# A change to a kernel

A Trainium2 kernel in raw Bass. Each change is traced through the code before it is run; then its result is given, and at the end why.

## The inputs

From the reference program:

~~~python
D_MODEL = 1024
BATCH = 1
SEQ = 256
DEPTH = 2
N_MIXERS = 2
N_META = 16
GRID_W = 64
NA_KH = 8
NA_KW = 16
NA_HEADS = 16
NA_HEAD_DIM = D_MODEL // NA_HEADS
DA_HEADS = 8
DA_HEAD_DIM = D_MODEL // (2 * DA_HEADS)
T5_BUCKETS = 32
T5_MAX_DIST = 128
Q_BLOCK = 128
D_FF = int(math.ceil(8 * D_MODEL / 3 / 128)) * 128
FFN_RES = 0.5
RMS_EPS = 1e-6
N_A_LAYERS = (DEPTH + 1) // 2
N_B_LAYERS = DEPTH // 2
DEPTH_2 = 1
MIX_WIDTH = D_MODEL
ATT_HEADS = 8
ATT_HEAD_DIM = 64
ATT_W = ATT_HEADS * ATT_HEAD_DIM
ROPE_DIM = ATT_HEAD_DIM // 4
ROPE_THETA = 500000.0
MOBA_BLOCK = 256
MOBA_TOPK = 3
Q_BLOCK_2 = 64
MLSTM_HEADS = 4
MLSTM_QK_DIM = 64
MLSTM_V_DIM = 128
ML_QK_W = MLSTM_HEADS * MLSTM_QK_DIM
ML_V_W = MLSTM_HEADS * MLSTM_V_DIM
MLSTM_CHUNK = 64
D_FF_2 = 4 * D_MODEL
EPS = 1e-6
IN_SPLITS = (ATT_W, ATT_W, ATT_W, ML_QK_W, ML_QK_W, ML_V_W, ML_V_W, MLSTM_HEADS, MLSTM_HEADS)
IN_WIDTH = 3 * ATT_W + 2 * ML_QK_W + 2 * ML_V_W + 2 * MLSTM_HEADS
_drawn_inputs = setup_inputs
def setup_inputs(seed=0):
    out = dict(first_inputs(seed))
    for name, value in second_inputs(seed + 1).items():
        if name != "x":
            out[name + "_2"] = value
    return out
def setup_inputs(seed=0):
    import zlib
    import numpy as np
    out = dict(_drawn_inputs(seed))
    spreads = {}
    factors = {'da_subln_g': 3.53,
     'g_mix_pre_2': 3.539,
     'b_igate_2': 64.0,
     'g_mlstm_out_2': 74.02,
     'g_mix_post_2': 16.738,
     'g_mlp_pre_2': 54.027,
     'g_mlp_post_2': 80.216}
    for name, (base, spread) in spreads.items():
        noise = np.random.default_rng([zlib.crc32(name.encode()), seed]).standard_normal(out[name].shape)
        drawn = base * np.exp(spread * noise) if base else spread * noise
        out[name] = __import__('jax').numpy.asarray(drawn.astype(out[name].dtype))
    for name, factor in factors.items():
        out[name] = (out[name] * factor).astype(out[name].dtype)
    return out
~~~

## The kernel

This version passes the check below. Parts that the changes do not touch are left out, as marked.

~~~python
import math
from contextlib import ExitStack
import numpy as np
import concourse.bass as bass
from concourse import mybir
ALU = mybir.AluOpType
ACT = mybir.ActivationFunctionType
AX_X = mybir.AxisListType.X
F32 = mybir.dt.float32
F32R = mybir.dt.float32r
I32 = mybir.dt.int32
P = 128
D = 1024
DC = D // P
NX = 256
NM = 16
NT = NX + NM
# ... lines 18 to 22 left out
GRID_W, GRID_H, NA_KH, NA_KW = 64, 4, 8, 16
# ... lines 24 to 35 left out
G_NA_BQKV = 96
G_NA_BO = 120
# ... lines 38 to 42 left out
G_SUBLN = 164
# ... lines 44 to 49 left out
NA, DA, MIX, MLP = 1, 4, 6, 7
# ... lines 51 to 69 left out
PHASES = phases()
# ... lines 71 to 87 left out
def program(nc, A, out):
    with ExitStack() as ctx:
        def sem(name):
            return ctx.enter_context(nc.semaphore(name))
        start = (nc.sbuf_base + 63) // 64 * 64
        cursor = [start]
        def sb(name, shape, dt=F32, at=None):
            cur = cursor if at is None else at
            t = nc.alloc_sbuf_tensor_at(name, shape, dt, offset=cur[0])
            cur[0] += (4 * int(np.prod(shape[1:])) + 63) // 64 * 64
            return t
# ... lines 99 to 109 left out
        z_at = cursor[0] - 8 * NT * 4
# ... lines 111 to 117 left out
        ident = sb("ident", [P, P])
# ... lines 119 to 122 left out
        row_recip = sb("row_recip", [P, 32])
        neg_max = sb("neg_max", [P, 32])
# ... lines 125 to 147 left out
        na_probs = sb("na_probs", [P, 16, NT], F32, c)
        c = [sq_at]
        gathered = sb("gathered", [P, 2, 2, P], F32, c)
# ... lines 151 to 161 left out
        assert c[0] <= z_at
        c = [end]
        line = sb("line", [8, 2 * NT - 1 - NM], F32, c)
        assert c[0] <= nc.sbuf_usable_end
        c = [region]
        proj = sb("proj", [P, 24, NT], F32, c)
        v_rows = sb("v_rows", [P, 2, D], F32, c)
# ... lines 169 to 172 left out
        v_blocks = sb("v_blocks", [P, 2, 512], F32, c)
        assert c[0] <= bias_at
        c = [y_at]
        o_rows = sb("o_rows", [P, 2, D], F32, c)
        c = [z_at]
        logits = sb("logits", [P, 2, NT], F32, c)
# ... lines 179 to 184 stand in the diff
        da_bias = sb("da_bias", [P, 8, 2, NT], F32, c)
        c = [bias_at]
        causal = sb("causal", [P, NX], F32, c)
        causal_t = sb("causal_t", [P, NX], F32, c)
# ... lines 189 to 212 left out
        acc = ctx.enter_context(nc.psum_tensor("acc", [P, 2, 2, 512], F32))
        aux = ctx.enter_context(nc.psum_tensor("aux", [P, 4, 512], F32))
        acc_flat = acc[:, :, :, :].rearrange("p a b n -> p (a b) n")
# ... lines 216 to 263 left out
        for k, tag in ((NA, "na"), (DA, "da"), (MIX, "mix")):
            mixers[k] = {n: sem(f"{tag}_{n}") for n in (
                "proj", "v_turned", "vm_turned", "v_copied", "v_copied_act", "vm_copied", "scores", "logits", "probs", "turned",
                "turned_copied", "turned_rest", "pv", "evicted", "stats", "weighted", "mixed", "o_step", "o_turned", "sd")}
        meta_scores = sem("meta_scores")
        meta_step = sem("meta_step")
        meta_exp = sem("meta_exp")
        meta_turn = sem("meta_turn")
        meta_copied = sem("meta_copied")
        meta_pv = sem("meta_pv")
# ... lines 274 to 279 stand in the diff
        rope_sin = sem("rope_sin")
        rope_mm = sem("rope_mm")
        rope_done = sem("rope_done")
        rope_cos = sem("rope_cos")
# ... lines 284 to 301 left out
        def source(phase_index, i, j):
            k, second = divmod(phase_index, 2)
            k0, nk = parts_of(phase_index)[j]
            if k in (NA, DA, MIX):
                first = {NA: A["na_w_qkv"][0], DA: A["da_w_qkv"][0], MIX: A["w_in_2"][0]}[k]
                last = {NA: A["na_w_o"][0], DA: A["da_w_o"][0], MIX: A["w_out_2"][0]}[k]
                if second:
                    return rows(last)[:, :, bass.ds(i * 4 * CW + j * CW, CW)]
                return rows(first)[:, :, bass.ds(i * -1024 + (2048 + j * CW), CW)]
# ... lines 311 to 314 left out
            layer, half = divmod([0, 2, 3, 5].index(k), 2)
            if second:
                return rows(A["ffn_w_down"][layer, half])[:, k0:k0 + nk, bass.ds(i * CW, CW)]
            w = A["ffn_w_up" if j % 2 else "ffn_w_gate"][layer, half]
            return rows(w)[:, :, bass.ds(i * 2 * CW + (j // 2) * CW, CW)]
# ... lines 320 to 327 stand in the diff
                                      na_bias[:, hd, t, ::-1], 64 * hd, 64, 2, True, o))
            else:
                for hd in range(8):
                    for t in range(2):
                        q = slice(64 * (hd % 2), 64 * (hd % 2) + 64)
                        w = P * (t + 1)
                        o = acc_flat[:, t, 64 * hd:64 * hd + 64]
                        units.append((proj[q, hd // 2, P * t:P * t + P], proj[q, 4 + hd // 2, 0:w], w,
                                      causal[:, NX - w:NX], 64 * hd, 64, t + 1, False, o))
            return units
        def da_unit(u):
            t, hd, half = u // 16, u // 2 % 8, u % 2
            q = slice(64 * half, 64 * half + 64)
            return proj[q, hd, P * t:P * t + P], proj[q, 8 + hd, 0:NT], da_bias[:, hd, t, ::-1]
# ... lines 342 to 344 left out
        def wait(eng, s, value):
            if isinstance(value, int) and value <= 0:
                return
            eng.wait_ge(s, value)
# ... lines 349 to 389 left out
            def between(n, panel):
                if n == 1:
                    if panel == 0:
                        sp.wait_ge(band_full, 16)
                        for t in range(2):
                            sp.dma_start(na_bias[:, :, t, 0:NM],
                                         band_dram[:, BANDS - NM:BANDS].partition_broadcast(P)).then_inc(bias_full, 16)
                    diagonals_in(panel)
                if n == 5:
                    if panel == 0:
                        sp.wait_ge(line_full, 16)
                        sp.wait_ge(h_ready, DC * (NA + 2))
                    if panel < 8:
                        da_bias_in(panel)
                if n == 11 and panel == 0:
                    sp.wait_ge(h_ready, DC * (DA + 2))
                    for dst, src in ((causal[:, :], A["causal"]), (causal_t[:, :], A["causal_t"]),
                                     (rotate[:, :], A["rotate"]), (pick[:, :], A["pick"]), (freq[:, :], A["freq"]),
                                     (pos_i[:, :], A["positions_2"][0].partition_broadcast(P)),
                                     (tail[:, :, :], rows(A["w_in_2"][0])[:, :, 3072:3080])):
                        sp.dma_start(dst, src).then_inc(mix_full, 16)
# ... lines 411 to 444 left out
        def _(pe):
# ... lines 446 to 511 left out
            def keep_warm(bank, count):
                for _ in range(count):
                    nc.tensor.matmul(bank[:, 0:P], ones[:, :], ones[:, :], start=True, stop=True)
# ... lines 515 to 548 left out
            def attention(k, between=None):
# ... lines 550 to 552 left out
                for step in range(n + 2):
# ... lines 554 to 563 left out
                    if step < n:
                        u = step
                        q, kk, w, bias, v0, vw, nb, rest, o = units[u]
                        wait(pe, s["logits"], u - 1)
                        keep_warm(aux[:, u % 2, 3 * P:], 1)
                        nc.tensor.matmul(aux[:, u % 2, 0:w], q, kk, start=True, stop=True).then_inc(s["scores"], 1)
                    if 1 <= step <= n:
                        u = step - 1
                        q, kk, w, bias, v0, vw, nb, rest, o = units[u]
                        pe.wait_ge(s["probs"], u + 1)
                        wait(pe, s["turned_copied"], u - 1)
                        if rest:
                            wait(pe, s["turned_rest"], u - 1)
                        bank = aux[:, 2 + u % 2, :]
                        for b in range(nb):
                            tr = nc.tensor.transpose(bank[:, P * b:P * b + P], probs[:, u % 2, P * b:P * b + P], ident[:, :])
                        if rest:
                            tr = nc.tensor.transpose(bank[0:NM, 2 * P:3 * P], probs[:, u % 2, NX:NT], ident[:, :])
                        tr.then_inc(s["turned"], 1)
                    if step >= 2:
                        u = step - 2
                        q, kk, w, bias, v0, vw, nb, rest, o = units[u]
                        pe.wait_ge(s["turned_copied"], u + 1)
                        if rest:
                            pe.wait_ge(s["turned_rest"], u + 1)
                        for b in range(nb):
                            mm = nc.tensor.matmul(o, turned[:, u % 2, P * b:P * b + P], v_rows[:, b, v0:v0 + vw],
                                                  start=b == 0, stop=b == nb - 1 and not rest)
                        if rest:
                            mm = nc.tensor.matmul(o, turned[0:NM, u % 2, 2 * P:3 * P], v_meta[:, v0:v0 + vw],
                                                  start=False, stop=True)
                        mm.then_inc(s["pv"], 1)
# ... lines 596 to 643 stand in the diff
                    if step == 0:
                        pe.wait_ge(s["vm_copied"], 1)
# ... lines 646 to 655 stand in the diff
                        o = acc_flat[:, idx % 4, 0:P]
                        v0 = P * (idx % 8)
                        pe.wait_ge(s["turned_copied"], idx + 1)
                        pe.wait_ge(s["turned_rest"], idx + 1)
                        wait(pe, s["evicted"], idx - 3)
                        for b in range(2):
                            nc.tensor.matmul(o, turned[:, idx % 2, P * b:P * b + P], v_rows[:, b, v0:v0 + P],
                                             start=b == 0, stop=False)
                        nc.tensor.matmul(o, turned[0:NM, idx % 2, 2 * P:3 * P], v_meta[:, v0:v0 + P],
                                         start=False, stop=True).then_inc(s["pv"], 1)
                    if 2 <= step < 18:
                        idx = step - 2
                        if idx == 0:
                            pe.wait_ge(s["v_copied_act"], 2)
                        pe.wait_ge(s["mixed"], idx + 1)
                        wait(pe, s["turned_copied"], idx - 1)
                        wait(pe, s["turned_rest"], idx - 1)
                        bank = aux[:, 2 + idx % 2, :]
                        for b in range(2):
                            nc.tensor.transpose(bank[:, P * b:P * b + P], da_mix[:, idx % 2, P * b:P * b + P], ident[:, :])
                        nc.tensor.transpose(bank[0:NM, 2 * P:3 * P], da_mix[:, idx % 2, NX:NT], ident[:, :])\
                            .then_inc(s["turned"], 1)
            def turn_heads(k, meta):
# ... lines 679 to 682 left out
                for c in range(8):
# ... lines 684 to 694 left out
                    for t in range(2):
                        tr = nc.tensor.transpose(aux[:, c % 4, P * t:P * t + P], o_rows[:, t, P * c:P * c + P], ident[:, :])
# ... lines 697 to 703 left out
            for c in range(DC):
                wait(pe, h_ready, c - 2)
                bank = aux[:, c % 3, :]
# ... lines 707 to 717 left out
            def gates():
                pe.wait_ge(tail_step, 1)
                for c in range(DC):
                    mm = product(aux[0:36, 2, 0:NX], tail_hi[:, c, :], tail_lo[:, c, :],
                                 x_hi[:, c, 0:NX], x_lo[:, c, 0:NX], c == 0, c == DC - 1)
                mm.then_inc(gates_mm, 1)
# ... lines 724 to 726 left out
            def rope_part(step):
# ... lines 728 to 731 left out
                if step in (2, 5, 9):
                    m = 1 + step // 4
                    pe.wait_ge(rope_done, 2 * m)
                    rotate_chunk(m, acc_flat[:, 2, :])
                    rotate_chunk(4 + m, acc_flat[:, 3, :])
# ... lines 737 to 739 left out
            for k in range(8):
                _, _, _, tokens, tokens_out = SUBS[k]
                from_x(2 * k, SPLIT_IN[k], tokens, 2 * k,
                       (lambda j: turn_values(k, j)) if k in (NA, DA, MIX) else None)
# ... lines 744 to 770 stand in the diff
                if k == DA:
                    da_attention()
                    turn_heads(k, False)
                if k == MIX:
                    s = mixers[k]
                    pe.wait_ge(s["v_copied"], 2)
                    keep_warm(aux[:, 0, :], 8)
# ... lines 778 to 780 left out
                    cols = acc_flat[:, 3, :]
                    for t in range(2):
                        nc.tensor.transpose(cols[:, 4 * t:4 * t + 4], gate[6][:, P * t:P * t + P], ident[0:4, 0:4])
                        tr = nc.tensor.transpose(cols[:, 8 + 4 * t:12 + 4 * t], gate[10][:, P * t:P * t + P], ident[0:4, 0:4])
                    tr.then_inc(cols_turned, 1)
                    pe.wait_ge(s["v_copied_act"], 2)
                    for step in range(5):
                        if step < 4:
                            hd = step
                            wait(pe, ml_w, hd - 1)
# ... lines 791 to 836 left out
        def _(act):
# ... lines 838 to 904 left out
            def output_steps(n, k):
                tokens = SUBS[k][4]
                groups_of = PHASES[n].panels // PHASES[n].groups
                def step(i, j):
# ... lines 909 to 911 left out
                    if (local + 1) % groups_of == 0:
                        g = local // groups_of
                        act.wait_ge(panel_used, PHASES[n].p0 + local + 1)
                        bias = [gains[:, b:b + 1] for b in range(G_NA_BO + 2 * g, G_NA_BO + 2 * g + 2)] if k == NA else None
# ... lines 916 to 920 left out
            def attention(k, between=None):
                s = mixers[k]
                units = attention_units(k)
                n = len(units)
                for u in range(n + 1):
                    if between is not None:
                        between(u)
                    if u < n:
                        w = units[u][2]
                        act.wait_ge(s["logits"], u + 1)
                        wait(act, s["turned"], u - 1)
                        nc.scalar.activation(probs[:, u % 2, 0:w], logits[:, u % 2, 0:w], ACT.Exp, scale=-1.0,
                                             bias=neg_max[:, u:u + 1], accum_out=row_sums[:, u:u + 1])\
                            .then_inc(s["probs"], 1)
                    if u >= 1 and units[u - 1][7]:
                        v = u - 1
                        act.wait_ge(s["turned_copied"], v + 1)
                        wait(act, s["pv"], v - 1)
                        nc.scalar.activation(turned[0:NM, v % 2, 2 * P:3 * P], aux[0:NM, 2 + v % 2, 2 * P:3 * P],
                                             ACT.Copy).then_inc(s["turned_rest"], 1)
            def na_attention(between):
                s = mixers[NA]
                for u in range(32):
                    between(u)
# ... lines 945 to 951 stand in the diff
            def da_attention():
                s = mixers[DA]
                def evict(idx):
                    t, hd = divmod(idx, 8)
                    act.wait_ge(s["pv"], idx + 1)
                    wait(act, s["stats"], idx - 7)
                    squares = sq[:, :, :, :].rearrange("p a b n -> p (a b n)")
                    nc.scalar.activation(squares[:, P * (idx % 8):P * (idx % 8) + P], acc_flat[:, idx % 4, 0:P],
                                         ACT.Square, accum_out=stat[:, 0, idx:idx + 1]).then_inc(s["stats"], 1)
                    nc.scalar.activation(o_rows[:, t, P * hd:P * hd + P], acc_flat[:, idx % 4, 0:P], ACT.Copy)\
                        .then_inc(s["evicted"], 1)
                for step in range(16 + 4):
                    if step < 16:
                        for u in (2 * step, 2 * step + 1):
                            act.wait_ge(s["logits"], u + 1)
                            if u % 2 == 0:
                                wait(act, s["mixed"], step - 1)
                            nc.scalar.activation(da_probs[:, u % 4, :], logits[:, u % 2, :], ACT.Exp, scale=-1.0,
                                                 bias=neg_max[:, u:u + 1], accum_out=row_sums[:, u:u + 1])\
                                .then_inc(s["probs"], 1)
                    if 2 <= step < 18:
                        idx = step - 2
                        act.wait_ge(s["turned_copied"], idx + 1)
                        wait(act, s["pv"], idx - 1)
# ... lines 976 to 1026 left out
            for k in range(8):
# ... lines 1028 to 1030 left out
                if k in (NA, DA, MIX):
                    s = mixers[k]
                    def step(i, j):
# ... lines 1034 to 1041 left out
                        if k == NA:
                            a = i * 4 + (ph.a0 + j)
                            act.wait_ge(acc_free, a + 1)
                            for m in range(2):
                                col = (2 - i) * 8 + 2 * j + m
                                ins = nc.scalar.activation(
                                    proj[:, col, :], z[:, j % 2, 0, m, :], ACT.Identity,
                                    bias=gains[:, G_NA_BQKV + col:G_NA_BQKV + col + 1])
                            ins.then_inc(s["proj"], 1)
# ... lines 1051 to 1057 stand in the diff
                        split_ahead(n, 2, 3)
                        for c in range(8):
                            act.wait_ge(s["o_turned"], c + 1)
                            nc.scalar.activation(x_hi[:, c, :], aux[:, c % 4, 0:NT], ACT.Copy).then_inc(x_hi_ready, 1)
                        act.wait_ge(lam_step, 2)
                        nc.scalar.activation(lam[:, 2:4], lam[:, 0:2], ACT.Exp).then_inc(lam_exp, 1)
                    if k == DA:
                        da_attention()
                        nc.scalar.activation(stat[:, 1, :], stat[:, 0, :], ACT.Sqrt, bias=eps[:, 0:1],
                                             scale=1.0 / P).then_inc(s["sd"], 1)
                        for c in range(8):
                            act.wait_ge(s["o_turned"], c + 1)
                            nc.scalar.activation(x_hi[:, c, 0:NX], aux[:, c % 4, 0:NX], ACT.Copy,
                                                 scale=gains[:, G_SUBLN:G_SUBLN + 1]).then_inc(x_hi_ready, 1)
                    if k == MIX:
                        for hd in range(4):
                            act.wait_ge(ml_logw, hd + 1)
                            act.wait_ge(cols_copied, 2)
                            wait(act, ml_w, hd - 1)
                            nc.scalar.activation(ex[:, hd % 2, 0:NX], ex[:, hd % 2, 0:NX], ACT.Exp,
                                                 bias=r_col[:, 0, hd:hd + 1])
                            nc.scalar.activation(ex[:, hd % 2, NX:3 * P], ex[:, hd % 2, NX:3 * P], ACT.Exp,
                                                 bias=r_col[:, 1, hd:hd + 1]).then_inc(ml_exp, 1)
                        attention(k)
                        act.wait_ge(ml_norm, 5)
                        nc.scalar.activation(stat[:, 1, 0:8], stat[:, 0, 0:8], ACT.Sqrt, bias=eps[:, 0:1],
                                             scale=1.0 / P).then_inc(s["sd"], 1)
# ... lines 1085 to 1125 left out
        def _(dve):
# ... lines 1127 to 1204 left out
            def output_steps(n, k):
# ... lines 1206 to 1208 left out
                def step(i, j):
                    local = 4 * i + j
                    p = ph.p0 + local
                    if (local + 1) % groups_of == 0:
                        g = local // groups_of
                        dve.wait_ge(sq_ready, 4 * (2 * k + 1) + g + 1)
                        if k == NA:
                            for m in range(2):
                                b = G_NA_BO + 2 * g + m
                                ins = nc.vector.tensor_scalar(y[:, 2 * g + m, 0:tokens], acc[:, g % 2, m, 0:tokens],
# ... lines 1219 to 1233 left out
            def attention(k, between=None):
                s = mixers[k]
                units = attention_units(k)
                n = len(units)
                for u in range(n + 1):
                    if between is not None:
                        between(u)
                    if u < n:
                        q, kk, w, bias, v0, vw, nb, rest, o = units[u]
                        dve.wait_ge(s["scores"], u + 1)
                        wait(dve, s["probs"], u - 1)
                        nc.vector.tensor_tensor_reduce(
                            out=logits[:, u % 2, 0:w], in0=aux[:, u % 2, 0:w], in1=bias, scale=-1.0,
                            scalar=3e38, op0=ALU.add, op1=ALU.min, accum_out=neg_max[:, u:u + 1])\
                            .then_inc(s["logits"], 1)
                    if u >= 1:
                        v = u - 1
                        nb = units[v][6]
                        dve.wait_ge(s["turned"], v + 1)
                        wait(dve, s["pv"], v - 1)
                        nc.vector.tensor_copy(turned[:, v % 2, 0:nb * P], aux[:, 2 + v % 2, 0:nb * P])\
                            .then_inc(s["turned_copied"], 1)
# ... lines 1256 to 1277 stand in the diff
                    u = 2 * idx
                    if part == 0:
                        dve.wait_ge(s["probs"], u + 2)
                        nc.vector.reciprocal(row_recip[:, u:u + 2], row_sums[:, u:u + 2]).then_inc(s["weighted"], 1)
                    else:
                        dve.wait_ge(s["weighted"], 3 * idx + 1)
                        nc.vector.tensor_tensor(row_recip[:, u + 1:u + 2], row_recip[:, u + 1:u + 2], lam[:, 5:6],
                                                ALU.mult).then_inc(s["weighted"], 1)
                def second_half(idx):
# ... lines 1287 to 1289 left out
                    nc.vector.tensor_scalar(second, second, row_recip[:, u + 1:u + 2], None, ALU.mult)\
                        .then_inc(s["weighted"], 1)
                def mix(idx):
                    u = 2 * idx
                    dve.wait_ge(s["weighted"], 3 * idx + 3)
                    wait(dve, s["turned"], idx - 1)
                    nc.vector.scalar_tensor_tensor(
                        out=da_mix[:, idx % 2, :], in0=da_probs[:, u % 4, :], scalar=row_recip[:, u:u + 1],
                        in1=da_probs[:, (u + 1) % 4, :], op0=ALU.mult, op1=ALU.subtract).then_inc(s["mixed"], 1)
                def negated_logits(u):
                    q, kk, bias = da_unit(u)
                    dve.wait_ge(s["scores"], u + 1)
                    wait(dve, s["probs"], u - 1)
                    nc.vector.tensor_tensor_reduce(
                        out=logits[:, u % 2, :], in0=aux[:, u % 2, 0:NT], in1=bias, scale=-1.0,
                        scalar=3e38, op0=ALU.add, op1=ALU.min, accum_out=neg_max[:, u:u + 1])\
                        .then_inc(s["logits"], 1)
                for step in range(16 + 2):
# ... lines 1308 to 1314 left out
                    if step >= 2:
                        idx = step - 2
                        dve.wait_ge(s["turned"], idx + 1)
                        wait(dve, s["pv"], idx - 1)
                        nc.vector.tensor_copy(turned[:, idx % 2, 0:2 * P], aux[:, 2 + idx % 2, 0:2 * P])\
                            .then_inc(s["turned_copied"], 1)
                    if 1 <= step < 17:
                        mix(step - 1)
            def evict_rows(k, first, tiles=(0, 1)):
# ... lines 1324 to 1335 stand in the diff
                        rec[:, t, :].unsqueeze(2).broadcast_to([P, 8, 64]), ALU.mult).then_inc(s["evicted"], 1)
            def mix_part(i, j):
                if (i, j) == (0, 2):
                    dve.wait_ge(mix_full, 16 * 7)
                    nc.vector.tensor_copy(angle[:, :], pos_i[:, :]).then_inc(rope_step, 1)
                    dve.wait_ge(rope_step, 1)
                    nc.vector.tensor_scalar(angle[:, :], angle[:, :], freq[:, 0:1], None, ALU.mult).then_inc(rope_step, 1)
                    dve.wait_ge(rope_step, 2)
                    magic = 1.5 * 2.0 ** 23
                    nc.vector.tensor_scalar(turns[:, :], angle[:, :], 1.0 / (2 * math.pi), magic, ALU.mult, ALU.add)\
# ... lines 1346 to 1352 left out
                    for nn, cc in enumerate((c1, c2, c3)):
                        nc.vector.scalar_tensor_tensor(out=angle[:, :], in0=turns[:, :], scalar=-cc, in1=angle[:, :],
                                                       op0=ALU.mult, op1=ALU.add).then_inc(rope_turns, 1)
# ... lines 1356 to 1359 left out
                    nc.vector.scalar_tensor_tensor(out=turns[:, :], in0=angle[:, :], scalar=-1.0, in1=angle[:, :],
                                                   op0=ALU.mult, op1=ALU.min).then_inc(rope_turns, 1)
# ... lines 1362 to 1445 left out
            for k in range(8):
# ... lines 1447 to 1449 left out
                if k in (NA, DA, MIX):
# ... lines 1451 to 1468 left out
                    if k == NA:
# ... lines 1470 to 1473 left out
                        def meta_part(u):
                            if u == 4:
                                dve.wait_ge(meta_scores, 1)
                                for odd in range(2):
                                    ins = nc.vector.tensor_tensor(
# ... lines 1479 to 1481 left out
                                ins.then_inc(meta_step, 1)
# ... lines 1483 to 1494 left out
                            if u == 11:
                                dve.wait_ge(meta_step, 4)
                                nc.vector.tensor_tensor(mp, mp, wide(2), ALU.mult).then_inc(meta_step, 1)
                            if u == 14:
# ... lines 1499 to 1506 stand in the diff
                                nc.vector.tensor_copy(o_meta[:, 512:D], acc_flat[0:NM, 3, :]).then_inc(meta_copied, 1)
                        na_attention(meta_part)
                        evict_rows(k, 8)
# ... lines 1510 to 1516 left out
                        nc.vector.tensor_scalar(lam[:, 5:6], lam[:, 4:5], LAMBDA_INIT, None, ALU.add).then_inc(lam_exp, 1)
# ... lines 1518 to 1667 left out
        def _(pool):
            def add_squares(event, tokens):
                for pair in range(1, 3 if event % 2 else 4):
                    pool.wait_ge(sq_ready, 4 * event + pair + 1)
                    wait(pool, sq_added, additions(event) + pair - 1)
                    nc.gpsimd.tensor_tensor(sq_sum[:, :, 0:tokens], sq_sum[:, :, 0:tokens],
                                            sq[:, pair % 2, :, 0:tokens], ALU.add).then_inc(sq_added, 1)
            def add_branch(k, tokens):
                for c in range(0, DC, 2 if k == MLP else 1):
                    pool.wait_ge(scaled_ready, DC * k + c + 1)
                    nc.gpsimd.tensor_tensor(h[:, c, 0:tokens], h[:, c, 0:tokens], scaled[:, c % 4, 0:tokens], ALU.add)\
                        .then_inc(h_ready, 1)
            for k in range(8):
                add_squares(2 * k, SUBS[k][3])
                if k == NA:
                    nc.gpsimd.memset(v_blocks[:, :, :], 0.0).then_inc(blocks_zeroed, 1)
                    pool.wait_ge(bias_full, 16 * (1 + 64 + 2))
                    for hd in range(16):
                        for t in range(2):
                            b = na_bias[:, hd, t, NM:NT].rearrange("p (y x) -> p y x", y=4)
                            nc.gpsimd.tensor_tensor(b, b, na_mask[:, :].unsqueeze(1).broadcast_to([P, 4, GRID_W]),
# ... lines 1689 to 1695 stand in the diff
                if k == MIX:
                    pool.wait_ge(mix_full, 16 * 7)
                    nc.gpsimd.memset(tail_hi[:, :, :].bitcast(F32), 0.0)
                    nc.gpsimd.memset(tail_lo[:, :, :].bitcast(F32), 0.0).then_inc(tail_hi_ready, 1)
# ... lines 1700 to 1708 left out
                    for m in range(4):
                        for c in (m, 4 + m):
                            nc.gpsimd.tensor_tensor(cosined[:, c, :], proj[:, c, 0:NX], cosine[:, :], ALU.mult)\
# ... lines 1712 to 1721 left out
def shape_constants():
# ... lines 1723 to 1725 left out
    first = np.clip(col - NA_KW // 2, 0, GRID_W - NA_KW)
# ... lines 1727 to 1737 left out
    for hd in range(4):
# ... lines 1739 to 1751 left out
def kernel(**inputs):
# ... lines 1753 to 1758 left out
    A = {name: nc.dram_tensor(f"in_{name}", a.shape, mybir.dt.from_np(a.dtype), kind="ExternalInput").ap()
# ... lines 1760 to 1764 left out
~~~

## The check

Each version is built for the chip and then run in the instruction-level simulator with its race detector on. The run must end, and the outputs must be finite and agree with the reference within bounds. A version can fail by a data race, a semaphore race, a deadlock, NaN or inf, wrong values, a read of memory that it has not written, or a refusal by the build. The simulator fills memory that was never written with NaN and refuses most reads of bytes that still belong to an earlier tile. The race detector takes semaphore waits and drains, with what follows from them, as order. Queue order serves between TensorE's matmuls and transposes, except in the row-tile case below; on another engine it does not order a compute instruction's write after an earlier compute instruction's read, whatever the distance. It also counts as data races, when nothing orders them, two engines on one PSUM bank and 32-partition quadrant, reads included; two matmuls from different row tiles of one tiling mode into one bank and quadrant; and two Pool instructions in which different Q7 cores both read or both write the same 16 partitions, the cores being counted from each operand's start partition. A wait on an engine's compute instruction covers its earlier compute instructions. Most reads of SBUF or PSUM bytes last written under another tensor's name are refused, padding included.

## Change 1, to the kernel above

~~~diff
--- before.py
+++ after.py
@@ -179,6 +179,10 @@
         probs = sb("probs", [P, 2, NT], F32, c)
         turned = sb("turned", [P, 2, 3 * P], F32, c)
         assert c[0] <= z_at + 8 * NT * 4
+        c = [z_at + 2 * NT * 4]
+        turned_pair = sb("turned_pair", [P, 2, 4 * P], F32, c)
+        turned_meta = sb("turned_meta", [P, 2, P], F32, c)
+        assert c[0] <= z_at + 8 * NT * 4
         c = [bias_at]
         na_bias = sb("na_bias", [P, 16, 2, NT], F32, c)
         c = [bias_at]
@@ -274,6 +278,9 @@
         blocks_zeroed = sem("blocks_zeroed")
         blocks_full = sem("blocks_full")
         meta_gathered = sem("meta_gathered")
+        keys_turned = sem("keys_turned")
+        keys_copied = sem("keys_copied")
+        blocks_added = sem("blocks_added")
         tail_step = sem("tail_step")
         tail_hi_ready = sem("tail_hi_ready")
         rope_step = sem("rope_step")
@@ -320,8 +327,8 @@
         def attention_units(k):
             units = []
             if k == NA:
-                for hd in range(16):
-                    for t in range(2):
+                for u in range(32):
+                        t, hd = u // 2 % 2, u // 4 * 2 + u % 2
                         q = slice(64 * (hd % 2), 64 * (hd % 2) + 64)
                         o = acc_flat[:, 2 * t + hd // 8, 64 * (hd % 8):64 * (hd % 8) + 64]
                         units.append((proj[q, hd // 2, P * t:P * t + P], proj[q, 8 + hd // 2, 0:NT], NT,
@@ -596,48 +603,60 @@
             def na_attention(between):
                 s = mixers[NA]
                 units = attention_units(NA)
-                n = len(units)
-                for step in range(n + 3):
-                    between(step)
+                def keys_turn(g):
+                    pe.wait_ge(meta_gathered, 16 * g + 16)
+                    for t in range(2):
+                        tr = nc.tensor.transpose(aux[:, t, 3 * P:4 * P], gathered[:, g, t, :], ident[:, :])
+                    tr.then_inc(keys_turned, 1)
+                def blocks_add(g):
+                    pe.wait_ge(keys_copied, g + 1)
+                    pe.wait_ge(blocks_full, 16 * 16)
+                    for t in range(2):
+                        mm = nc.tensor.matmul(acc_flat[:, 2 * t + g, :], turned_meta[:, t, :], v_blocks[:, g, :],
+                                              start=False, stop=True)
+                    mm.then_inc(blocks_added, 1)
+                for step in range(16 + 3):
                     if step == 0:
                         pe.wait_ge(s["vm_copied"], 1)
+                        pe.wait_ge(s["proj"], 9)
+                    if step == 1:
+                        pe.wait_ge(s["v_copied_act"], 2)
                     if step == 2:
-                        pe.wait_ge(s["v_copied_act"], 2)
-                    if step in (0, 2):
-                        pe.wait_ge(s["proj"], 9 if step == 0 else 12)
-                    if step < n:
-                        u = step
-                        q, kk, w, bias, v0, vw, nb, rest, o = units[u]
-                        wait(pe, s["logits"], u - 1)
-                        if step < 4:
-                            keep_warm(aux[:, u % 2, 3 * P:], 2)
-                        nc.tensor.matmul(aux[:, u % 2, 0:w], q, kk, start=True, stop=True).then_inc(s["scores"], 1)
-                    if 2 <= step < n + 2:
-                        u = step - 2
-                        t, last = u % 2, u % 16 >= 14
-                        pe.wait_ge(s["probs"], u + 1)
-                        wait(pe, s["turned_copied"], u - 1)
-                        bank = aux[:, 2 + u % 2, :]
-                        for b in range(2):
-                            tr = nc.tensor.transpose(bank[:, P * b:P * b + P], na_probs[:, u % 16, P * b:P * b + P],
-                                                     ident[:, :])
-                        if last:
-                            pe.wait_ge(meta_gathered, u + 1)
-                            tr = nc.tensor.transpose(bank[:, 2 * P:3 * P], gathered[:, u // 16, t, :], ident[:, :])
+                        pe.wait_ge(s["proj"], 12)
+                    between(step)
+                    if step < 16:
+                        wait(pe, s["logits"], 2 * step)
+                        if step < 3:
+                            keep_warm(aux[:, 0, 3 * P:], 3)
+                        if step == 9:
+                            keys_turn(0)
+                        for u in (2 * step, 2 * step + 1):
+                            q, kk = units[u][0:2]
+                            nc.tensor.matmul(aux[:, u % 2, 0:NT], q, kk, start=True, stop=True).then_inc(s["scores"], 1)
+                    if 1 <= step <= 16:
+                        pair = step - 1
+                        wait(pe, s["turned_copied"], pair - 1)
+                        for u in (2 * pair, 2 * pair + 1):
+                            pe.wait_ge(s["probs"], u + 1)
+                            for b in range(2):
+                                tr = nc.tensor.transpose(
+                                    aux[:, 2 + pair % 2, 2 * P * (u % 2) + P * b:2 * P * (u % 2) + P * b + P],
+                                    na_probs[:, u % 16, P * b:P * b + P], ident[:, :])
                         tr.then_inc(s["turned"], 1)
-                    if step >= 3:
-                        u = step - 3
-                        q, kk, w, bias, v0, vw, nb, rest, o = units[u]
-                        g, t, last = u // 16, u % 2, u % 16 >= 14
-                        pe.wait_ge(s["turned_copied"], u + 1)
-                        for b in range(2):
-                            mm = nc.tensor.matmul(o, turned[:, u % 2, P * b:P * b + P], v_rows[:, b, v0:v0 + vw],
-                                                  start=b == 0 and u % 16 < 2, stop=False)
-                        if last:
-                            pe.wait_ge(blocks_full, 16 * 16)
-                            mm = nc.tensor.matmul(acc_flat[:, 2 * t + g, :], turned[:, u % 2, 2 * P:3 * P], v_blocks[:, g, :],
-                                                  start=False, stop=True)
+                    if step == 16:
+                        keys_turn(1)
+                    if 2 <= step <= 17:
+                        pair = step - 2
+                        pe.wait_ge(s["turned_copied"], pair + 1)
+                        for u in (2 * pair, 2 * pair + 1):
+                            v0, o = units[u][4], units[u][8]
+                            for b in range(2):
+                                w = 2 * P * (u % 2) + P * b
+                                mm = nc.tensor.matmul(o, turned_pair[:, pair % 2, w:w + P], v_rows[:, b, v0:v0 + 64],
+                                                      start=b == 0 and u % 16 in (0, 2), stop=False)
                         mm.then_inc(s["pv"], 1)
+                    if step in (10, 17):
+                        blocks_add(step // 17)
             def da_attention():
                 s = mixers[DA]
                 for step in range(16 + 3):
@@ -646,10 +665,10 @@
                     if step in (0, 2):
                         pe.wait_ge(acc_free, PHASES[2 * DA].a0 + (9 if step == 0 else 12))
                     if step < 16:
+                        wait(pe, s["logits"], 2 * step)
+                        keep_warm(aux[:, 0, 3 * P:], 6 if step < 4 else 1)
                         for u in (2 * step, 2 * step + 1):
                             q, kk, bias = da_unit(u)
-                            wait(pe, s["logits"], u - 1)
-                            keep_warm(aux[:, u % 2, 3 * P:], 3 if step < 4 else u % 2)
                             nc.tensor.matmul(aux[:, u % 2, 0:NT], q, kk, start=True, stop=True).then_inc(s["scores"], 1)
                     if step >= 3:
                         idx = step - 3
@@ -744,27 +763,27 @@
                 if k == NA:
                     s = mixers[NA]
                     def meta_part(step):
-                        if step == 3:
+                        if step == 2:
                             for hd in range(16):
                                 q = slice(64 * (hd % 2), 64 * (hd % 2) + 64)
                                 mm = nc.tensor.matmul(
                                     acc_flat[0:NM, 1 + 2 * (hd % 2), NM * (hd // 2):NM * (hd // 2) + NM],
                                     proj[q, hd // 2, NX:NT], proj[q, 8 + hd // 2, NX:NT], start=True, stop=True)
                             mm.then_inc(meta_scores, 1)
-                        if step == 13:
+                        if step == 6:
                             pe.wait_ge(meta_step, 5)
                             for g in range(2):
                                 tr = nc.tensor.transpose(acc_flat[:, 3, NM * g:NM * g + NM], meta_probs[:, 8 * g:8 * g + 8, :],
                                                          ident[0:NM, 0:NM])
                             tr.then_inc(meta_turn, 1)
-                        if step == 16:
+                        if step == 8:
                             pe.wait_ge(meta_copied, 1)
                             pe.wait_ge(blocks_full, 16 * 16)
                             for g in range(2):
                                 mm = nc.tensor.matmul(acc_flat[0:NM, 1 + 2 * g, :], meta_turned[:, g, :], v_blocks[:, g, :],
                                                       start=True, stop=True)
                             mm.then_inc(meta_pv, 1)
-                        if step == 19:
+                        if step == 10:
                             pe.wait_ge(meta_copied, 2)
                     na_attention(meta_part)
                     turn_heads(k, True)
@@ -945,7 +964,7 @@
                     act.wait_ge(s["logits"], u + 1)
                     if u == 0:
                         act.wait_ge(panel_used, PHASES[2 * NA].p0 + 12)
-                    wait(act, s["turned"], u - 15)
+                    wait(act, s["turned"], u // 2 - 7)
                     wait(act, meta_gathered, u - 15)
                     nc.scalar.activation(na_probs[:, u % 16, :], logits[:, u % 2, :], ACT.Exp, scale=-1.0,
                                          bias=neg_max[:, u:u + 1], accum_out=row_sums[:, u:u + 1]).then_inc(s["probs"], 1)
@@ -1051,7 +1070,7 @@
                     bodies(n, step)
                     if k == NA:
                         def meta_part(u):
-                            if u == 8:
+                            if u == 9:
                                 act.wait_ge(meta_step, 3)
                                 nc.scalar.activation(meta_probs[:, :, :], meta_probs[:, :, :], ACT.Exp).then_inc(meta_exp, 1)
                         na_attention(meta_part)
@@ -1256,22 +1275,28 @@
             def na_attention(between):
                 s = mixers[NA]
                 units = attention_units(NA)
-                for u in range(32 + 2):
-                    between(u)
-                    if u < 32:
-                        dve.wait_ge(s["scores"], u + 1)
-                        wait(dve, s["probs"], u - 1)
-                        nc.vector.tensor_tensor_reduce(
-                            out=logits[:, u % 2, :], in0=aux[:, u % 2, 0:NT], in1=units[u][3], scale=-1.0,
-                            scalar=3e38, op0=ALU.add, op1=ALU.min, accum_out=neg_max[:, u:u + 1])\
-                            .then_inc(s["logits"], 1)
-                    if u >= 2:
-                        v = u - 2
-                        w = 3 * P if v % 16 >= 14 else 2 * P
+                def keys_copy(g):
+                    dve.wait_ge(keys_turned, g + 1)
+                    wait(dve, blocks_added, g)
+                    nc.vector.tensor_copy(turned_meta[:, :, :], aux[:, 0:2, 3 * P:4 * P]).then_inc(keys_copied, 1)
+                for pair in range(16 + 1):
+                    if pair < 16:
+                        for u in (2 * pair, 2 * pair + 1):
+                            between(u)
+                            dve.wait_ge(s["scores"], u + 1)
+                            wait(dve, s["probs"], u - 1)
+                            nc.vector.tensor_tensor_reduce(
+                                out=logits[:, u % 2, :], in0=aux[:, u % 2, 0:NT], in1=units[u][3], scale=-1.0,
+                                scalar=3e38, op0=ALU.add, op1=ALU.min, accum_out=neg_max[:, u:u + 1])\
+                                .then_inc(s["logits"], 1)
+                    if pair == 9:
+                        keys_copy(0)
+                    if pair >= 1:
+                        v = pair - 1
                         dve.wait_ge(s["turned"], v + 1)
                         wait(dve, s["pv"], v - 1)
-                        nc.vector.tensor_copy(turned[:, v % 2, 0:w], aux[:, 2 + v % 2, 0:w])\
-                            .then_inc(s["turned_copied"], 1)
+                        nc.vector.tensor_copy(turned_pair[:, v % 2, :], aux[:, 2 + v % 2, :]).then_inc(s["turned_copied"], 1)
+                keys_copy(1)
             def da_attention():
                 s = mixers[DA]
                 def weights(idx, part):
@@ -1324,12 +1349,25 @@
                 s = mixers[k]
                 units = slice(2 * first, 2 * first + 16)
                 if 0 in tiles:
-                    dve.wait_ge(s["pv"], 2 * first + 16)
+                    if k == NA:
+                        dve.wait_ge(blocks_added, first // 8 + 1)
+                    else:
+                        dve.wait_ge(s["pv"], 2 * first + 16)
                     nc.vector.reciprocal(row_recip[:, units], row_sums[:, units]).then_inc(s["o_step"], 1)
                     dve.wait_ge(s["o_step"], first // 8 + 1)
                 rec = row_recip[:, units].rearrange("p (h t) -> p t h", t=2)
+                if k == NA:
+                    rec = row_recip[:, units].rearrange("p (i t b) -> p t i b", t=2, b=2)
                 for t in tiles:
                     bank = acc_flat[:, 2 * t + first // 8, :] if k == NA else acc_flat[:, t, :]
+                    if k == NA:
+                        for b in range(2):
+                            ins = nc.vector.tensor_tensor(
+                                o_rows[:, t, 64 * first:64 * first + 512].rearrange("p (i b n) -> p i b n", b=2, n=64)[:, :, b, :],
+                                bank.rearrange("p (i b n) -> p i b n", b=2, n=64)[:, :, b, :],
+                                rec[:, t, :, b].unsqueeze(2).broadcast_to([P, 4, 64]), ALU.mult)
+                        ins.then_inc(s["evicted"], 1)
+                        continue
                     nc.vector.tensor_tensor(
                         o_rows[:, t, 64 * first:64 * first + 512].rearrange("p (h n) -> p h n", n=64),
                         bank.rearrange("p (h n) -> p h n", n=64),
@@ -1499,8 +1537,8 @@
                                 dve.wait_ge(meta_turn, 1)
                                 nc.vector.tensor_copy(meta_turned[:, :, :].rearrange("p a b -> p (a b)"),
                                                       acc_flat[:, 3, 0:2 * NM]).then_inc(meta_copied, 1)
-                            if u in (22, 26):
-                                evict_rows(NA, 0, ((u - 22) // 4,))
+                            if u in (26, 28):
+                                evict_rows(NA, 0, ((u - 26) // 2,))
                             if u == 18:
                                 dve.wait_ge(meta_pv, 1)
                                 nc.vector.tensor_copy(o_meta[:, 0:512], acc_flat[0:NM, 1, :])
@@ -1689,7 +1727,7 @@
                                                     ALU.add).then_inc(masked, 1)
                 if k == NA:
                     for u in range(32):
-                        hd, t = divmod(u, 2)
+                        t, hd = u // 2 % 2, u // 4 * 2 + u % 2
                         pool.wait_ge(mixers[NA]["probs"], u + 1)
                         nc.gpsimd.tensor_copy(gathered[:, hd // 8, t, NM * (hd % 8):NM * (hd % 8) + NM],
                                               na_probs[:, u % 16, NX:NT]).then_inc(meta_gathered, 1)
~~~

### Trace

1. The hunks, in order.
 - SBUF: new `turned_pair` and `turned_meta` in the z area.
 - Semaphores: `keys_turned`, `keys_copied`, `blocks_added`.
 - `attention_units(NA)`: unit order becomes `t = u // 2 % 2`, `hd = u // 4 * 2 + u % 2`.
 - PE `na_attention`: two units per step; meta keys are transposed into `aux[:, 0:2, 3P:4P]`; `blocks_add` writes `acc_flat` banks 2t+g.
 - PE `da_attention`: waits `logits` at 2*step, then warms bank 0.
 - PE `meta_part`: steps become 2, 6, 8, 10.
 - ACT: the `turned` wait becomes `u // 2 - 7`; the meta Exp moves to u 9.
 - DVE `na_attention`: pairs, with `keys_copy` after pair 9 and after the loop.
 - `evict_rows`: waits `blocks_added` and uses a new `rec` layout; early evictions move to u 26 and 28.
 - Pool: the same unit order for `gathered`.

2. Space. The z area is 8*272*4 = 8704 bytes. `logits` takes 2176, `turned_pair` 2*512*4 = 4096 and `turned_meta` 1024, ending at 7296, so the assert holds. Each new name is written by DVE before PE reads it: `turned_pair` by the pair copy before `turned_copied`, `turned_meta` by `keys_copy` before `keys_copied`. ACT's reads of z in the projection precede its Exp for unit 0, and the first `turned_pair` write waits `turned` 1, which follows `probs` 2. That wait covers ACT's earlier instructions.

3. Unit order. u=0,1 give t 0, heads 0,1; u=2,3 give t 1, heads 0,1; u=15 gives t 1, head 7; u=16 gives t 0, head 8; u=31 gives t 1, head 15. In `evict_rows`, `(i t b)` maps index 4i+2t+b to head 2i+b, which agrees. Pool uses the same formula, and 16 increments of `meta_gathered` cover heads 0 to 7 for both t. Values line up.

4. Does the start flag wipe a live group? It is set for b 0 at u%16 in (0, 2): u=0 bank 0, u=2 bank 2, u=16 bank 1, u=18 bank 3. Each bank gets one clear and later heads use other columns, which by the Trainium skill's PSUM page overwrite where bits are clear. `blocks_add` then accumulates over all 512 columns, after all heads of its group: pair 7 is PV'd at step 9 and `blocks_add(0)` comes at step 10; pair 15 at step 17, then `blocks_add(1)`. Sound.

5. Do meta banks 1 and 3 collide with heads 8 to 15? Those start with pair 8 at step 10. `meta_part(10)` waits `meta_copied` 2, and DVE gives it at u=18, after `meta_pv` from step 8. Closed.

6. Progress around the meta work. PE step 6 waits `meta_step` 5, which DVE raises at u=11, in pair 5; its scores come from step 5. DVE u=14 waits `meta_turn` from step 6. PE step 8 waits `meta_copied` 1 from pair 7. DVE u=18 waits `meta_pv` from step 8. No cycle among these. The DVE lines between u=4 and u=11, with any wait on `meta_exp`, are left out; ACT issues that Exp before unit 9 and after unit 8.

7. Ring reuse. ACT overwrites `na_probs` slot 0 at u=16 after `turned` 1, the transposes of units 0 and 1; at u=17 again 1; at u=31, 8, the pair of units 14 and 15. `turned_pair` slot v%2 waits `pv` v-1, the previous user. Aux bank 2+pair%2 waits `turned_copied` pair-1. All correct.

8. Now the aux banks 0 and 1, which carry scores and, at columns 384 to 511, the turned keys. Ordinary steps: PE step s waits `logits` 2s, meaning units up to 2s-1 are consumed, then writes both banks. At step 9, that is `logits` 18; `keys_turn(0)` writes both banks, then scores 18 and 19 follow on the same engine. No DVE read is open there.

9. DVE pair 9: `logits` for u=18 and u=19 bring the semaphore to 20. Only afterwards does `if pair == 9: keys_copy(0)` run `tensor_copy(turned_meta, aux[:, 0:2, 3 * P:4 * P])`, reading banks 0 and 1 on all four quadrants. It increments `keys_copied` to 1.

10. Could PE already write those banks? Step 10 runs `between(10)`, satisfied by `meta_copied` 2 at u=18, then `wait(pe, s["logits"], 20)`. That is met when unit 19's reduce finishes, before `keys_copy(0)` necessarily completes. PE then issues scores 20 into `aux[:, 0, 0:NT]` and 21 into `aux[:, 1, 0:NT]`. Columns 0 to 271 are disjoint from 384 to 511, but bank and quadrant are the same. The PSUM page makes a TensorE write beside a VectorE read of one bank and quadrant a collision, whatever the columns.

11. Does another wait close it? PE's last `turned_copied` waits before those scores are at step 9: 7 for the transposes and 8 for PV pair 7. Value 9 is raised by DVE after `keys_copy(0)`, in v=8, and PE waits for it only in step 10's PV, behind the scores. The `keys_copied` wait sits in `blocks_add(0)`, at the end of step 10. Step 9's `probs` waits of 17 and 18 come from ACT work that depends on earlier logits. Nothing orders the copy before the two matmuls.

12. The second use, for contrast. `keys_turn(1)` at step 16 follows `probs` 32, so all logits are read, and no later score follows; the next user of those banks comes after `blocks_add(1)` waits `keys_copied` 2. Clean. `turned_meta` is rewritten after `blocks_added` 1. Early evictions at u=26 and 28 read banks 0 and 2 while PE writes 1 and 3. The DA hunk waits for both reads before warming bank 0, hence is stricter than before.

13. Weighing. Arithmetic, space and the visible waits hold. One hole remains at PE step 10: score matmuls 20 and 21 against `keys_copy(0)` in aux banks 0 and 1. It is present on every schedule as missing order, and PE is likely to arrive just as the copy starts. The left-out meta lines leave a small chance of a stall earlier. The forecast is a PSUM bank race.

Verdict before the run: it fails with a data race (chance of passing: 6 in 100).

### Result

The version failed with a data race.

~~~text
PsumBankConflict: PSUM bank conflict (core 0): PE WRITE(aux) and the earlier DVE READ(aux) both use PSUM bank 4, partitions 0-31, and nothing orders them: the earlier instruction is DVE instruction #226 and engine PE is only synchronized with DVE instructions through #225.
Prior Instruction I-12592 : DVE TensorCopy wait:S[keys_turned]>=1 out=[dt.float32@turned_meta_107_set:[[256, 128], [1, 256]]] in=[dt.float32@aux_set+384:[[2048, 128], [512, 2], [1, 128]]]  update:S[keys_copied]++1
Current Instruction I-2854 :  PE Matmult wait:S[na_logits]>=20 out=[dt.float32@aux_set:[[2048, 128], [1, 272]]] in=[dt.float32@proj_95_set+3536:[[6528, 64], [1, 272]], dt.float32@proj_95_set+1360:[[6528, 64], [1, 128]]] start_tensor_calc=True stop_tensor_calc=True tile_size=(64, 128) tile_position=(0, 0)  update:S[na_scores]++1
~~~

## Trying a fix

Steps 10 and 11 of the trace found this fault. DVE TensorCopy #226 is `keys_copy(0)`, and the PE Matmult waiting `na_logits` >= 20 is score 20, into bank 4; PE knows DVE only through #225. PE must wait `keys_copied` 1 before scores 20 and 21.

~~~diff
--- before.py
+++ after.py
@@ -627,4 +627,6 @@
                     if step < 16:
                         wait(pe, s["logits"], 2 * step)
+                        if step == 10:
+                            pe.wait_ge(keys_copied, 1)
                         if step < 3:
                             keep_warm(aux[:, 0, 3 * P:], 3)
~~~

The new wait orders `keys_copy(0)` before both score matmuls of step 10, so banks 0 and 1 of `aux` are free. No cycle arises: the copy needs `keys_turned` 1 and reduces 18 and 19, all fed by PE step 9. The second increment of `keys_copied` needs `keys_turn(1)`, which PE issues later. Remaining risk lies in the early evictions, the new `rec` views, and left-out lines that count `turned` or `pv` for NA. Chance of passing: 87 in 100.

The patched version passed the check.

The run confirms that `pe.wait_ge(keys_copied, 1)` removes the reported race and that no second fault hid behind it, in the simulator; the patched version was not run on a chip. The patch cures the fault. It gives up only the freedom to issue scores 20 and 21 while `keys_copy(0)` is still reading. It is not the only possible place: `keys_copy(0)` issued after DVE's wait for `scores` 20 and before the reduce of unit 19 would be covered by `logits` 20. That form was not run, and no run tested the other hunks alone.

## Why change 1 failed

The deciding rule is the bank rule, which the Trainium skill's PSUM page gives and the race detector applies: two engines in one bank and 32-partition quadrant need an order, whatever the columns.

Before the change, the turned keys lay in `bank[:, 2 * P:3 * P]`, and the `turned` copy that drained them was the one that `s["turned_copied"]` reported to PE before it wrote that bank again. The change moved them to the score banks, where the guard counted only reduces.

A chip could be harmed too. That page measures the error `PSUM_COLLISION` and wrong data for colliding reads, here the turned meta probabilities. This kernel's own timing on a chip is not run.

The trace in hindsight. The forecast was right, and by the reported cause. Steps 10 and 11 decided it. Both hold on a recount, as do the 7296 bytes of step 2 and the `turned` values 1 and 8 of step 7.

Step 6 rested partly on left-out DVE lines between u=4 and u=11. The failing run reached the score matmul of step 10, which settles that doubt. The trace named no second fault. Its closings for `keys_turn(1)`, the early evictions and the unit order agree with the simulator pass of the patched version, which settles nothing about a chip.

To carry over. When a change parks a second product in spare columns of a PSUM bank that another engine drains, check that the next access to that bank and quadrant by another engine, here a TensorE write, is ordered after the new read as well, by its own wait or by one that follows from it. A semaphore raised by an earlier instruction on the reader's engine does not cover a read issued after it.
